# A change to a kernel

A Trainium2 kernel in Tile. Each change is traced through the code before it is run; then its result is given, and at the end why.

## The inputs

From the reference program:

~~~python
D_MODEL = 1024
BATCH = 1
SEQ = 1024
DEPTH = 1
CHUNK = 64
Q_BLOCK = 128
EPS = 1e-6
MAX_STREAM_OFFSET = 4096
D_RNN = D_MODEL
LRU_BLOCK_W = 256
LRU_BLOCKS = D_RNN // LRU_BLOCK_W
CONV_W = 4
LRU_C = 8.0
MLA_HEADS = 16
V_HEAD = D_MODEL // MLA_HEADS
QK_NOPE = 64
QK_ROPE = 32
QK_HEAD = QK_NOPE + QK_ROPE
Q_LORA = 768
KV_LORA = 256
ROPE_THETA = 10000.0
N_BRANCH = 2
IN_SPLITS = (D_RNN, D_RNN, Q_LORA, KV_LORA, QK_ROPE, N_BRANCH * D_MODEL)
D_IN = sum(IN_SPLITS)
N_GROUPS = 4
EXPERTS_PER_GROUP = 8
N_EXPERTS = N_GROUPS * EXPERTS_PER_GROUP
TOP_K = 2
D_EXPERT = 256
MOE_BLOCK = 128
kernel_name = "hybrid_rglru_mla_hiermoe_block"
~~~

The reference program's inputs, by name, type and shape:

~~~text
x: float32 [1, 1024, 1024]
positions: int32 [1, 1024]
norm_mix_g: float32 [1, 1024]
w_in: float32 [1, 1024, 5152]
conv_w: float32 [1, 4, 1024]
conv_b: float32 [1, 1024]
lru_wa: float32 [1, 4, 256, 256]
lru_ba: float32 [1, 1024]
lru_wx: float32 [1, 4, 256, 256]
lru_bx: float32 [1, 1024]
lru_lambda: float32 [1, 1024]
q_a_g: float32 [1, 768]
w_uq: float32 [1, 768, 1536]
kv_a_g: float32 [1, 256]
w_ukv: float32 [1, 256, 2048]
q_norm_g: float32 [1, 96]
k_norm_g: float32 [1, 96]
w_out: float32 [1, 1024, 1024]
norm_ffn_g: float32 [1, 1024]
router_group_w: float32 [1, 1024, 4]
router_group_b: float32 [1, 4]
router_expert_w: float32 [1, 1024, 32]
router_expert_b: float32 [1, 32]
w_gate: float32 [1, 32, 1024, 256]
w_up: float32 [1, 32, 1024, 256]
w_down: float32 [1, 32, 256, 1024]
~~~

## The kernel

This version passes the check below. Parts that the changes do not touch are left out, as marked.

~~~python
# ... lines 1 to 4 stand in the diff
from concourse import mybir
from concourse.masks import make_identity
from concourse._compat import with_exitstack
F32 = mybir.dt.float32
F32R = mybir.dt.float32r
BF16 = mybir.dt.bfloat16
I32 = mybir.dt.int32
AF = mybir.ActivationFunctionType
OP = mybir.AluOpType
AX = mybir.AxisListType
PSUM = bass.MemoryType.PSUM
P = 128
T = 1024
D = 1024
NT = T // P
KD = D // P
QL, KVL = 768, 256
H, DN, DR, DV = 16, 64, 32, 64
DQ = DN + DR
NG, EG = 4, 8
NE = NG * EG
DE = 256
EPS = 1e-6
C_X, C_G, C_Q, C_KV, C_PE, C_GA, C_GB = 0, 1024, 2048, 2816, 3072, 3104, 4128
HG = 4
NEG = -1.0e30
OOB = 1 << 20
@with_exitstack
def block_kernel(ctx: ExitStack, tc, a, out, dbg=None):
    nc = tc.nc
    V, S, G, TE = nc.vector, nc.scalar, nc.gpsimd, nc.tensor
# ... lines 36 to 38 left out
    def bcast_row(ap1, n):
        return bass.AP(tensor=ap1.tensor, offset=ap1.offset, ap=[[0, P], [1, n]])
    cst = ctx.enter_context(tc.tile_pool(name="cst", bufs=1))
    dram = ctx.enter_context(tc.tile_pool(name="dram", bufs=1, space=bass.MemoryType.DRAM))
    a_d = dram.tile([D, T], F32, name="a_d")
    b_d = dram.tile([D, T], F32, name="b_d")
    q_d = dram.tile([T, H * DQ], F32, name="q_d")
    k_d = dram.tile([T, H * DN], F32, name="k_d")
    v_d = dram.tile([T, H * DV], F32, name="v_d")
    r_d = dram.tile([H // 2, 4, 512], F32, name="r_d")
    xs = dram.tile([T, D], F32, name="xs")
    table = dram.tile([T * NE, 2], I32, name="table")
    ident = cst.tile([P, P], F32)
# ... lines 52 to 57 stand in the diff
        n = int(np.prod(shape))
        view = lambda t: t if len(shape) == 1 else t.rearrange("p (a b) -> p a b", a=shape[0])
        gi = pool.tile([P, n], I32, tag=f"rsi{n}", name="rs_i")
        tt = pool.tile([P, n], F32, tag=f"rst{n}", name="rs_t")
# ... lines 62 to 74 stand in the diff
        if cp[0] % 2:
            S.copy(dst, src)
        else:
            V.tensor_copy(dst, src)
    slots = []
    def add_slots(n, **kw):
        for _ in range(n):
            slots.append(ctx.enter_context(tc.tile_pool(name=f"slot{len(slots)}", bufs=1, reuse_waits="tile", **kw)))
    def new(i, dt=F32):
        return slots[i].tile([P, 1024], dt, tag=f"s{i}", name=f"s{i}")
    add_slots(11)
    up = tc.alloc_tile_pool(name="up", bufs=1, reuse_waits="tile")
    uh = [up.tile([P, KD, 512], F32R, name=f"uh{i}") for i in range(2)]
    ul = [up.tile([P, KD, 512], F32R, name=f"ul{i}") for i in range(2)]
    psW = ctx.enter_context(tc.tile_pool(name="psW", bufs=3, space=PSUM))
    banks = [0, 4]
    def bank2(nm="ps"):
        banks[0] += 1
        if banks[0] % banks[1] == 0:
            return psW.tile([P, 2, 512], F32, tag="po", name=nm, bufs=1)
        return psW.tile([P, 2, 512], F32, tag="ps", name=nm)
    def bank(nm="ps"):
        return bank2(nm)[:, 0]
    w_in_v = w_in.rearrange("(k p) f -> p k f", p=P)
    w_wa, w_wx = a["lru_wa"][0], a["lru_wx"][0]
    turn, raws = [0, 0], [3]
    def raw_tile():
        turn[0] += 1
        return new(turn[0] % raws[0])
    def hl_tile():
# ... lines 105 to 180 stand in the diff
    r0 = 0
    for nm, n in (("conv_w", 32), ("conv_b", 8), ("lru_ba", 8), ("lru_bx", 8), ("lru_lambda", 8),
                  ("q_a_g", 6), ("kv_a_g", 2), ("norm_ffn_g", 8)):
        src = a[nm][0]
        if nm == "conv_w":
            src = src.rearrange("c (k p) -> (c k) p", p=P)
        else:
            src = src.rearrange("(k p) -> k p", p=P)
        nc.scalar.dma_start(prow[r0:r0 + n, :], src)
        rows[nm] = r0
        r0 += n
    for nm in ("q_norm_g", "k_norm_g"):
# ... lines 193 to 215 left out
    rk = cst.tile([P, NT, H], F32)
    def decay_consts(w0):
        lam = pcol[:, rows["lru_lambda"]:rows["lru_lambda"] + 8]
        ab, z, s1, s2, pl = (w0.tile([P, 8], F32, name=f"dc{i}") for i in range(5))
        V.scalar_tensor_tensor(ab, lam, -1.0, lam, op0=OP.mult, op1=OP.min)
        S.activation(z, ab, AF.Exp)
        V.tensor_scalar(s1, z, 2.0, None, op0=OP.add)
        V.reciprocal(s1, s1)
        V.tensor_tensor(s1, s1, z, op=OP.mult)
        V.tensor_tensor(s2, s1, s1, op=OP.mult)
# ... lines 226 to 229 left out
        V.tensor_tensor(pl, pl, s1, op=OP.mult)
        V.tensor_scalar(ab, lam, -1.0, 0.0, op0=OP.mult, op1=OP.max)
        V.scalar_tensor_tensor(sp4, pl, 2.0, ab, op0=OP.mult, op1=OP.add)
        V.tensor_scalar(sp4, sp4, 4.0, None, op0=OP.mult)
# ... lines 234 to 242 left out
        for i, nm in enumerate(("q_norm_g", "k_norm_g")):
# ... lines 244 to 282 left out
    with tc.tile_pool(name="wD", bufs=1, side="right", reuse_waits="tile") as wD:
        big = lambda tag, bufs=1, n=T, dt=F32: wD.tile([P, n], dt, tag=tag, name=tag, bufs=bufs)
        for fp in range(4):
# ... lines 286 to 310 left out
            for j in range(2):
# ... lines 312 to 327 left out
                av, a2, hh, gg = big("av"), big("a2"), big("hh"), big("gg")
# ... lines 329 to 335 left out
                V.tensor_tensor_scan(hh, av, a2, initial=0.0, op0=OP.mult, op1=OP.add)
                proj_ft(C_G + P * ft, lambda ps: S.activation(gg, ps, AF.Gelu_apprx_tanh))
                V.tensor_tensor(gg, hh, gg, op=OP.mult)
# ... lines 339 to 341 left out
                rope_tables(wD)
    lp = tc.alloc_tile_pool(name="lp", bufs=1, side="right", reuse_waits="tile")
    ch = lp.tile([P, 8, T], F32R, name="ch")
# ... lines 345 to 352 stand in the diff
                g1 = col("q_a_g", ft) if ft < 6 else col("kv_a_g", ft - 6)
                if ft in (0, 6):
                    S.activation(sacc[w], ps, AF.Square)
                else:
                    sq = wB.tile([P, T], F32, tag="sq", name="sq")
                    S.activation(sq, ps, AF.Square)
                    V.tensor_tensor(sacc[w], sacc[w], sq, op=OP.add)
                S.activation(ch[:, ft], ps, AF.Copy, scale=g1)
                V.scalar_tensor_tensor(cl[:, ft], ps, g1, ch[:, ft].bitcast(F32), op0=OP.mult, op1=OP.subtract)
            proj_ft(C_Q + P * ft, ev)
# ... lines 363 to 369 stand in the diff
                t1 = wB.tile([P, NT, DR], F32, name="t1", bufs=1)
                V.tensor_tensor(kpeR, kp, tC[:, 1], op=OP.mult)
                V.tensor_tensor(t1[:, :, :16], kp[:, :, 16:], tS[:, 1, :, :16], op=OP.mult)
                V.tensor_tensor(t1[:, :, 16:], kp[:, :, :16], tS[:, 1, :, 16:], op=OP.mult)
                V.tensor_tensor(kpeR, kpeR, t1, op=OP.add)
            if ft in (7, 5):
                w, n, dst = (1, KVL, rkv) if ft == 7 else (0, QL, rq)
# ... lines 377 to 392 left out
        st = raw_tile().rearrange("p (k f) -> p k f", k=2)
        nc.sync.dma_start(st, a["w_ukv"][0].rearrange("(k p) f -> p k f", p=P)[:, :, g * 512:(g + 1) * 512])
        wh, wl = (new(i, F32R).rearrange("p (k f) -> p k f", k=2) for i in ((9, 10) if g % 2 == 0 else (7, 8)))
# ... lines 396 to 409 left out
        wh, wl = ukv[g]
# ... lines 411 to 435 left out
    def queries(g, hb, wC, between=lambda: None):
# ... lines 437 to 475 left out
    YR, AD, BD, RB, RR = 13, 14, 15, 16, 0
# ... lines 477 to 498 left out
        G.affine_select(out=t, in_=t, compare_op=OP.not_equal, fill=val, base=-r, pattern=[[-1, NT], [0, 64]],
                        channel_multiplier=1)
# ... lines 501 to 504 left out
    G.affine_select(out=ck, in_=ck, compare_op=OP.is_gt, fill=1.0, base=R1, pattern=[[0, T]], channel_multiplier=-1)
# ... lines 506 to 535 left out
        src = loaded.pop((pp, j, w))
        hi, lo = sets[pp % 2][j][2 * w:2 * w + 2]
        pt = bank2("ptq").rearrange("p h (c t) -> p (h c) t", c=4)[:DQ]
        for i in range(NT):
            TE.transpose(pt[:, i], src[:, i], ident)
        pt = pt.rearrange("p i t -> p (i t)")
# ... lines 542 to 544 left out
        ps = bank2("psm")
# ... lines 546 to 558 left out
        pt = bank2("ptm")
# ... lines 560 to 573 left out
        ps = bank2("pss")
# ... lines 575 to 587 left out
    po = {}
# ... lines 589 to 591 left out
            po[pp] = psW.tile([P, 2, 512], F32, tag="po", name="po", bufs=1)
# ... lines 593 to 605 left out
    def finish1(pp):
        yr, ad, bd = new(YR), new(AD), new(BD)
# ... lines 608 to 611 left out
    def finish2(pp):
        ps = bank2("psn")[:, 0]
        for j in range(2):
            for hf in range(2):
                g = 2 * j + hf
                TE.matmul(ps[32 * g:32 * g + 32], ones[:, :32], acc[pp, j][:, hf * 512:(hf + 1) * 512],
                          start=True, stop=True, tile_position=(0, 32 * g))
        rr, rb_ = new(RR)[:, :512], new(RB)
        V.reciprocal(rr, ps)
        nc.sync.dma_start(r_d[pp], rr[0:P:32])
        for j in range(2):
# ... lines 623 to 633 stand in the diff
        if hf == 0:
            last["t"] = [new(i) for i in (9, 10, 25, 26)]
            nc.sync.dma_start(last["t"][1], a_d[pp * P:(pp + 1) * P, :])
            nc.sync.dma_start(last["t"][2], b_d[pp * P:(pp + 1) * P, :])
        sl = slice(hf * 512, (hf + 1) * 512)
        yr, ad, bd, rc = (t[:, sl] for t in last["t"])
        ps = bank("psn")
        for j in range(2):
            TE.matmul(ps[j * DV:(j + 1) * DV], ones[:, :DV], acc[pp, j][:, sl], start=True, stop=True,
                      tile_position=(0, j * DV))
# ... lines 644 to 650 stand in the diff
        if c < 2:
            for w in (1, 0):
                turn_head(pp, c, w)
                if pp + 1 < NP:
                    load_qk(pp + 1, c, w)
        elif c < 4:
# ... lines 657 to 664 left out
    with tc.tile_pool(name="wC", bufs=2, side="right", reuse_waits="tile") as wC:
# ... lines 666 to 672 left out
        V.tensor_tensor(ssk, ssk, sspe.unsqueeze(2).to_broadcast([P, NT, H]), op=OP.add)
        flat = lambda t: t.rearrange("p i h -> p (i h)")
        norm_scale(flat(rk), flat(ssk), [NT * H], wC)
    with tc.tile_pool(name="wC", bufs=2, side="right", reuse_waits="tile") as wC:
        between = {(3, 0): lambda: ahead(0, 4), (3, 1): lambda: ahead(0, 5)}
        for g in range(4):
            for hb in range(2):
# ... lines 680 to 682 left out
                if g == 1:
                    for w in (1, 0):
                        load_qk(0, hb, w)
                    for w in (1, 0):
                        turn_head(0, hb, w)
                elif g == 2:
                    ahead(0, 2 + hb)
    lp.release()
# ... lines 691 to 698 stand in the diff
            load_qk(1, j, w)
    load_v(0)
    prev = None
    for pp in range(NP):
        for c in range(NT):
            pTs = [scores(pp, c, j) for j in range(2)]
            ahead(pp + 1, c)
            if prev is not None:
                attend(*prev)
            prev = (pp, c, pTs)
# ... lines 709 to 716 left out
            if pp == NP - 1:
                if c == 2:
                    load_wo(0)
                elif c == 4:
                    finish_half(0)
# ... lines 722 to 737 stand in the diff
        nc.sync.dma_start(wr[:, :, NG:], a["router_expert_w"][0].rearrange("(k p) f -> p k f", p=P))
        r0 = rows["norm_ffn_g"]
# ... lines 740 to 809 stand in the diff
        G.tensor_tensor(xn, xn, gffn, op=OP.mult)
        nc.sync.dma_start(xs[i * P:(i + 1) * P, :], xn)
# ... lines 812 to 824 stand in the diff
        for k in range(4):
            TE.matmul(pl, xT[:, k, :], wr[:, 4 * c + k, :], start=(k == 0), stop=(k == 3))
        if c == 0:
# ... lines 828 to 895 stand in the diff
            h1.append(new(H1[i]))
            nc.sync.dma_start(h1[i], x[i * P:(i + 1) * P, :])
    load_h(range(4))
    finish_half(1)
    load_h(range(4, NT))
    router_consts()
# ... lines 902 to 951 stand in the diff
            for k in range(KD):
                TE.transpose(pt[:, k, :], xgv[:, k, :], ident)
            xh, xl = (k3(new(i, F32R)) for i in XTM[n % 2])
            split(xh, xl, pt)
            return xh, xl
        def gate_up(xp, hl):
            xh, xl = xp
            pp = bank2("pg")
            pg = pp[:, 0].rearrange("p (u f) -> p u f", u=2)
            for u in range(2):
                for k in range(KD):
# ... lines 963 to 969 stand in the diff
        def turn_h(pp, hb):
            hbv = hb.rearrange("p (c k) -> p k c", k=2)
# ... lines 972 to 988 stand in the diff
                for g2, s2 in scat:
# ... lines 990 to 1030 stand in the diff
        "router_group_w", "router_group_b", "router_expert_w", "router_expert_b", "w_gate", "w_up", "w_down"]
def kernel(**inputs):
    import concourse.bacc as _bacc
    import concourse.tile as _tile
    from concourse.bass_utils import run_bass_kernel_spmd as _run
# ... lines 1036 to 1046 left out
~~~

## The check

Each version is built for the chip and then run in the instruction-level simulator with its race detector on. The run must end, and the outputs must be finite and agree with the reference within bounds. A version can fail by a data race, a semaphore race, a deadlock, NaN or inf, wrong values, a read of memory that it has not written, or a refusal by the build. The simulator fills memory that was never written with NaN and refuses most reads of bytes that still belong to an earlier tile. Tile gives a tile its slot at its first write; tiles of one tag take their slots in the order in which the code first writes them, while other ready work may be reordered; a deadlock over slots is found when the kernel is built. The race detector takes semaphore waits and drains, with what follows from them, as order. Queue order serves between TensorE's matmuls and transposes, except in the row-tile case below; on another engine it does not order a compute instruction's write after an earlier compute instruction's read, whatever the distance. It also counts as data races, when nothing orders them, two engines on one PSUM bank and 32-partition quadrant, reads included; two matmuls from different row tiles of one tiling mode into one bank and quadrant; and two Pool instructions in which different Q7 cores both read or both write the same 16 partitions, the cores being counted from each operand's start partition. A wait on an engine's compute instruction covers its earlier compute instructions. Most reads of SBUF or PSUM bytes last written under another tensor's name are refused, padding included.

## Change 1, to the kernel above

~~~diff
--- before.py
+++ after.py
@@ -1,4 +1,5 @@
 import math
+from collections import deque
 from contextlib import ExitStack
 import numpy as np
 import concourse.bass as bass
@@ -52,6 +53,7 @@
     make_identity(nc, ident)
     magic = cst.tile([P, 128], I32)
     G.memset(magic, 0x5F3759DF + 1)
+    fold = cst.tile([P, DR], F32)
     ones = cst.tile([P, P], F32)
     G.memset(ones, 1.0)
     def rsqrt(dst, src, shape, pool):
@@ -62,13 +64,19 @@
         g3, t, y = view(gi), view(tt), view(gi.bitcast(F32))
         V.tensor_scalar(g3, src.bitcast(I32), 1, -1, op0=OP.arith_shift_right, op1=OP.bitwise_xor)
         V.tensor_tensor(gi, gi, magic[:, :n], op=OP.add)
+        if n == 1:
+            hs = pool.tile([P, 1], F32, tag="rsh", name="rs_h")
+            V.tensor_scalar(hs, src, -0.5, None, op0=OP.mult)
+            for it in range(3):
+                V.scalar_tensor_tensor(t, y, y, hs, op0=OP.mult, op1=OP.mult)
+                V.scalar_tensor_tensor(dst if it == 2 else y, t, 1.5, y, op0=OP.add, op1=OP.mult)
+            return
         for it in range(3):
             V.tensor_tensor(t, y, y, op=OP.mult)
             V.scalar_tensor_tensor(t, t, -0.5, src, op0=OP.mult, op1=OP.mult)
             V.scalar_tensor_tensor(dst if it == 2 else y, t, 1.5, y, op0=OP.add, op1=OP.mult)
-    def split(hi, lo, src):
-        S.copy(hi, src)
-        V.tensor_tensor(lo, src, hi.bitcast(F32), op=OP.subtract)
+    def split(hi, lo, src, by=V):
+        return S.copy(hi, src), by.tensor_tensor(lo, src, hi.bitcast(F32), op=OP.subtract)
     cp = [0]
     def evac(dst, src):
         cp[0] += 1
@@ -105,76 +113,92 @@
         turn[1] += 1
         return new(3 + turn[1] % 4, F32R), new(7 + turn[1] % 4, F32R)
     begun = {}
-    def proj_weights(c0, m=P):
-        st = raw_tile()[:, :KD * m].rearrange("p (k f) -> p k f", k=KD)
-        nc.sync.dma_start(st, w_in_v[:, :, c0:c0 + m])
-        wh, wl = (t[:, :KD * m].rearrange("p (k f) -> p k f", k=KD) for t in hl_tile())
-        split(wh, wl, st)
+    def proj_weights(c0, by=V):
+        st = raw_tile().rearrange("p (k f) -> p k f", k=KD)
+        nc.sync.dma_start(st, w_in_v[:, :, c0:c0 + P])
+        wh, wl = (t.rearrange("p (k f) -> p k f", k=KD) for t in hl_tile())
+        split(wh, wl, st, by)
         return wh, wl
+    def proj_part(ps, w, hf, sl):
+        wh, wl = w
+        for n, (l, r) in enumerate(((wh, uh[hf]), (wl, uh[hf]), (wh, ul[hf]))):
+            for k in range(KD):
+                TE.matmul(ps[:, hf, sl], l[:, k], r[:, k, sl], start=(n == 0 and k == 0), stop=(n == 2 and k == KD - 1))
     def proj_half(ps, w, hf):
         wh, wl = w
         for k in range(KD):
             TE.matmul(ps[:, hf], wh[:, k], uh[hf][:, k], start=(k == 0), stop=False)
             TE.matmul(ps[:, hf], wh[:, k], ul[hf][:, k], start=False, stop=False)
             TE.matmul(ps[:, hf], wl[:, k], uh[hf][:, k], start=False, stop=(k == KD - 1))
-    def proj_ft(c0, done, m=P):
+    def proj_ft(c0, done):
         if c0 in begun:
             ps, w = begun.pop(c0)
+            proj_part(ps, w, 1, slice(256, 512))
         else:
-            w = proj_weights(c0, m)
-            ps = bank2()[:m]
+            w = proj_weights(c0)
+            ps = bank2()
             proj_half(ps, w, 0)
-        proj_half(ps, w, 1)
+            proj_half(ps, w, 1)
         done(ps.rearrange("p h t -> p (h t)"))
     with tc.tile_pool(name="wA", bufs=4, side="right", reuse_waits="tile") as wA:
         gmix = wA.tile([P, D], F32, name="gmix", bufs=1)
-        xts, ss, rs = {}, {}, {}
+        xts, rs = {}, {}
         def load_x(i):
             xts[i] = wA.tile([P, D], F32, tag="xt", name="xt")
             nc.sync.dma_start(xts[i], x[i * P:(i + 1) * P, :])
-        def prepare(g):
-            ss[g] = wA.tile([P, 2], F32, tag="ss", name="ss")
-            rs[g] = wA.tile([P, 2], F32, tag="rs", name="rs")
-            for q in range(2):
-                i = 2 * g + q
-                xn = wA.tile([P, D], F32, tag="xn", name="xn")
-                S.activation(xn, xts[i], AF.Square, accum_out=ss[g][:, q:q + 1])
-                xns[i] = xn
-            V.tensor_scalar(ss[g], ss[g], 1.0 / D, EPS, op0=OP.mult, op1=OP.add)
-            rsqrt(rs[g], ss[g], [2], wA)
-        def turn_tile(i, pt, pool=False):
-            xn, r = xns[i], rs[i // 2][:, i % 2:i % 2 + 1]
-            if pool:
-                done = S.activation(xn, xts[i], AF.Copy, scale=r)
+        def prepare(i):
+            ss, rs[i] = (wA.tile([P, 1], F32, tag=nm, name=nm) for nm in ("ss", "rs"))
+            xns[i] = wA.tile([P, D], F32, tag="xn", name="xn")
+            S.activation(xns[i], xts[i], AF.Square, scale=D ** -0.5, accum_out=ss)
+            V.tensor_scalar(ss, ss, EPS, None, op0=OP.add)
+            rsqrt(rs[i], ss, [1], wA)
+        def turn_tile(i, tag):
+            xn, r = xns[i], rs[i]
+            if i % 2 and i > 3:
+                S.activation(xn, xts[i], AF.Copy, scale=r)
                 G.tensor_tensor(xn, xn, gmix, op=OP.mult)
             else:
-                done = V.scalar_tensor_tensor(xn, xts[i], r, gmix, op0=OP.mult, op1=OP.mult)
+                V.scalar_tensor_tensor(xn, xts[i], r, gmix, op0=OP.mult, op1=OP.mult)
             hh, ii = divmod(i, 4)
+            pt = psW.tile([P, 2, 512], F32, tag=tag, name="pt", bufs=1 if tag == "po" else 3)
             pt = pt.rearrange("p h (c t) -> p (h c) t", c=4)
             for k in range(KD):
                 TE.transpose(pt[:, k], xn[:, k * P:(k + 1) * P], ident)
             split(uh[hh][:, :, ii * P:(ii + 1) * P], ul[hh][:, :, ii * P:(ii + 1) * P], pt)
-            return done
+        def begin(c0, by):
+            begun[c0] = [None, proj_weights(c0, by=by)]
+        def start_part(c0, q):
+            if begun[c0][0] is None:
+                begun[c0][0] = psW.tile([P, 2, 512], F32, tag="ps", name="pp")
+            proj_part(*begun[c0], q // 2, slice(256 * (q % 2), 256 * (q % 2) + 256))
         xns = {}
+        first = (C_X, C_X + P, C_GA)
         load_x(0)
-        nc.scalar.dma_start(gmix, bcast_row(a["norm_mix_g"], D))
-        for i in range(1, 4):
-            load_x(i)
-        prepare(0)
-        prepare(1)
-        for i in range(4):
-            scaled = turn_tile(i, psW.tile([P, 2, 512], F32, tag="ps", name="pt"), i % 2 == 1)
-        for c0 in (C_X, C_X + P, C_GA):
-            with tc.issue_after(scaled.ins):
-                begun[c0] = psW.tile([P, 2, 512], F32, tag="ps", name="pp"), proj_weights(c0)
+        load_x(1)
+        nc.sync.dma_start(gmix, bcast_row(a["norm_mix_g"], D))
+        for i in range(2):
+            prepare(i)
+        begin(first[0], G)
+        for i in range(2):
+            turn_tile(i, "ps")
+            load_x(2 + i)
+        for i in range(2, 4):
+            prepare(i)
+        begin(first[1], G)
+        begin(first[2], V)
         for i in range(4, NT):
             load_x(i)
-        prepare(2)
-        prepare(3)
-        for i in range(4, NT):
-            turn_tile(i, psW.tile([P, 2, 512], F32, tag="po", name="pt", bufs=1), i % 2 == 1)
-        for ps, w in begun.values():
-            proj_half(ps, w, 0)
+        for q in range(3):
+            for n, c0 in enumerate(first):
+                start_part(c0, q)
+                if n < 2:
+                    turn_tile(2 * q + 2 + n, "po")
+            if q < 2:
+                for i in range(2):
+                    prepare(2 * q + 4 + i)
+    V.tensor_tensor(fold, ident[:, :DR], ident[:, DR:2 * DR], op=OP.add)
+    for g in range(2, 4):
+        V.tensor_tensor(fold, fold, ident[:, g * DR:(g + 1) * DR], op=OP.add)
     rows = {}
     prow = cst.tile([P, P], F32)
     G.memset(prow, 0.0)
@@ -345,8 +369,17 @@
     cl = lp.tile([P, 8, T], F32R, name="cl")
     with tc.tile_pool(name="wB", bufs=2, side="right", reuse_waits="tile") as wB:
         sacc = [wB.tile([P, T], F32, name=f"sa{w}", bufs=1) for w in range(2)]
-        kpT = wB.tile([DR, T], F32, name="kpT", bufs=1)
-        proj_ft(C_PE, lambda ps: S.copy(kpT, ps), m=DR)
+        kpT = wB.tile([P, T], F32, name="kpT", bufs=1)
+        wpe = raw_tile()[:, :KD * DR].rearrange("p (k f) -> p k f", k=KD)
+        nc.sync.dma_start(wpe, w_in_v[:, :, C_PE:C_PE + DR])
+        ps = bank2()
+        for hf in range(2):
+            for j in range(2):
+                for n, r in enumerate((uh, ul)):
+                    for g in range(4):
+                        TE.matmul(ps[32 * g:32 * g + 32, hf], wpe[:, 2 * g + j], r[hf][:, 2 * g + j].bitcast(F32),
+                                  start=(j == 0 and n == 0), stop=(j == 1 and n == 1), tile_position=(0, 32 * g))
+        S.copy(kpT, ps.rearrange("p h t -> p (h t)"))
         for ft in (6, 7, 0, 1, 2, 3, 4, 5):
             def ev(ps):
                 w = 0 if ft < 6 else 1
@@ -363,7 +396,7 @@
             if ft == 7:
                 kp = bank("kp").rearrange("p (i d) -> p i d", d=DR)[:, :NT]
                 for i in range(NT):
-                    TE.transpose(kp[:, i], kpT[:, i * P:(i + 1) * P], ident[:DR, :DR])
+                    TE.matmul(kp[:, i], kpT[:, i * P:(i + 1) * P], fold, start=True, stop=True)
                 ksq = wB.tile([P, NT, DR], F32, name="ksq", bufs=1)
                 S.activation(ksq, kp, AF.Square)
                 V.tensor_reduce(sspe, ksq, axis=AX.X, op=OP.add)
@@ -623,11 +656,14 @@
             nc.sync.dma_start(rb_[j * DV:(j + 1) * DV],
                               r_d[pp, 2 * j:2 * j + 2].rearrange("a t -> (a t)").partition_broadcast(DV))
         fin[pp].append(rb_)
+    def merge(pp, tiles, y, ad):
+        for n, i in enumerate(tiles):
+            V.tensor_tensor(mT[i][:, pp], y[:, n * P:(n + 1) * P], ad[:, n * P:(n + 1) * P], op=OP.add)
     def finish3(pp):
         yr, ad, bd, rb_ = fin.pop(pp)
         V.tensor_tensor(yr, yr, rb_, op=OP.mult)
         V.scalar_tensor_tensor(yr, bd, 1.0, yr, op0=OP.add, op1=OP.mult)
-        V.tensor_tensor(mT[:, pp, :], yr, ad, op=OP.add)
+        merge(pp, range(NT), yr, ad)
     last = {}
     def finish_half(hf):
         pp = NP - 1
@@ -644,7 +680,7 @@
         V.reciprocal(rc, ps)
         V.tensor_tensor(yr, po[pp][:, hf], rc, op=OP.mult)
         V.scalar_tensor_tensor(yr, bd, 1.0, yr, op0=OP.add, op1=OP.mult)
-        V.tensor_tensor(mT[:, pp, sl], yr, ad, op=OP.add)
+        merge(pp, range(4 * hf, 4 * hf + 4), yr, ad)
     def ahead(pp, c):
         if pp >= NP:
             return
@@ -691,8 +727,8 @@
     rp.release()
     banks[1] = 1 << 30
     add_slots(12)
-    mp = tc.alloc_tile_pool(name="mp", bufs=1, side="right", reuse_waits="tile")
-    mT = mp.tile([P, KD, T], F32, name="mT")
+    add_slots(9, side="right")
+    mT = [new(39 + i).rearrange("p (k t) -> p k t", k=KD) for i in range(NT)]
     make_set(1)
     for j in range(2):
         for w in range(2):
@@ -722,16 +758,20 @@
     attend(*prev)
     k3 = lambda t: t.rearrange("p (k t) -> p k t", k=KD)
     H1, MH, ML = (27, 29, 30, 28, 9, 10, 25, 26), (37, 35), (38, 36)
-    GF, XN, XT = 13, (14, 15), (16, 0)
+    GF, XN, XT = 13, (14, 15), 16
     hp = tc.alloc_tile_pool(name="hp", bufs=1, reuse_waits="tile")
     idx = hp.tile([P, NE, 2], I32, name="idx")
     nblk = hp.tile([P, NE + 1], I32, name="nblk")
+    vals = hp.tile([P, NT, 2, 2], F32, name="vals")
+    rank8 = hp.tile([P, NT, 2], F32, name="rank8")
+    gi8 = hp.tile([P, NT], F32, name="gi8")
+    ei8 = hp.tile([P, NT, 2], F32, name="ei8")
     wE1 = tc.alloc_tile_pool(name="wE1", bufs=1, reuse_waits="tile")
     wE = tc.alloc_tile_pool(name="wE", bufs=2, reuse_waits="tile")
     wr = wE1.tile([P, KD, NG + NE], F32, name="wr")
     rb = wE1.tile([P, NG + NE], F32, name="rb")
     io = wE1.tile([P, EG], F32, name="io")
-    tid = wE1.tile([P, NT], I32, name="tid")
+    io128 = wE1.tile([P, P], F32, name="io128")
     striu = wE1.tile([P, P], F32, name="striu")
     def router_consts():
         nc.sync.dma_start(wr[:, :, :NG], a["router_group_w"][0].rearrange("(k p) f -> p k f", p=P))
@@ -740,70 +780,76 @@
         V.tensor_tensor(wr, wr, pcol[:, r0:r0 + KD].unsqueeze(2).to_broadcast([P, KD, NG + NE]), op=OP.mult)
         for nm, lo, n in (("router_group_b", 0, NG), ("router_expert_b", NG, NE)):
             nc.sync.dma_start(rb[:, lo:lo + n], bcast_row(a[nm], n))
-        fill = new(31, I32)[:, :T * NE // P * 2]
-        G.memset(fill, 0)
-        G.memset(fill.rearrange("p (f o) -> p f o", o=2)[:, :, 0], OOB)
-        nc.sync.dma_start(table.rearrange("(p f) o -> p (f o)", p=P), fill)
         G.iota(io, pattern=[[1, EG]], base=-64, channel_multiplier=0, allow_small_or_imprecise_dtypes=True)
-        G.iota(tid, pattern=[[P, NT]], base=0, channel_multiplier=1)
+        G.iota(io128, pattern=[[1, P]], base=0, channel_multiplier=0, allow_small_or_imprecise_dtypes=True)
+        for q in range(2):
+            G.iota(vals[:, :, q, 0], pattern=[[P, NT]], base=-OOB, channel_multiplier=1, allow_small_or_imprecise_dtypes=True)
         G.affine_select(out=striu, in_=ones, compare_op=OP.is_gt, fill=0.0, base=0,
                         pattern=[[1, P]], channel_multiplier=-1)
-    def out_part(n, i, c):
+    def out_part(n, i, c, between):
         mh, ml = k3(new(MH[n % 2], F32R)), k3(new(ML[n % 2], F32R))
-        split(mh, ml, mT[:, :, i * P:(i + 1) * P])
+        split(mh, ml, mT[i])
         u = bank2("ph")
         for k in range(KD):
+            if k == 3:
+                q = between()
             for m, (l, r) in enumerate(((mh, 0), (mh, 1), (ml, 0))):
                 TE.matmul(u[:, 0], l[:, k], wo[c][k // 2][r][:, k % 2], start=(k == 0 and m == 0),
                           stop=(k == KD - 1 and m == 2))
         h = h1[i][:, c * 512:(c + 1) * 512]
         V.scalar_tensor_tensor(h, u[:, 0], 0.5, h, op0=OP.mult, op1=OP.add)
-        return i, c, u
-    used = [0]
-    GU = ((17, 18, 19, 20), (23, 24, 1, 2), (27, 29, 30, 28), (9, 10, 3, 4))
-    DN_ = ((21, 22), (31, 32), (33, 34), (5, 6), (47, 48))
-    HL = (7, 8, 11, 12, 39, 40, 41, 42, 43, 44, 45, 46)
-    YT, XTM = (16, 0), ((35, 36), (37, 38))
+        return (i, c, u), q
+    free = deque([31, 32, 33, 34, 47, 0, 1, 2, 39, 40, 27, 41, 29, 42, 30, 43, 28, 44, 9, 45, 10, 46, 7, 8, 11, 12, 26])
+    HL, HD = (17, 18, 19, 20, 21, 22, 23, 24), (3, 4, 5, 6)
+    YT, XTM = (16, 48), ((35, 36), (37, 38))
     order = [g * EG + j for j in range(EG) for g in range(NG)]
-    def load_expert(e):
-        w6 = [new(i) for i in GU[used[0] % len(GU)] + DN_[used[0] % len(DN_)]]
-        used[0] += 1
-        if isinstance(e, int):
-            g_, u_, d_ = (a[nm][0, e] for nm in ("w_gate", "w_up", "w_down"))
+    ws = {}
+    def load_part(n, e, q):
+        src = a[("w_gate", "w_up", "w_down")[q // 2]][0]
+        src = src[e] if isinstance(e, int) else src[bass.ds(e, 1)].rearrange("o a b -> (o a) b")
+        slot = free.popleft()
+        t = new(slot)
+        if q < 4:
+            nc.sync.dma_start(t.rearrange("p (k f) -> p k f", k=4),
+                              src.rearrange("(p k) f -> p k f", k=KD)[:, 4 * (q % 2):4 * (q % 2) + 4])
         else:
-            g_, u_, d_ = (a[nm][0, bass.ds(e, 1)].rearrange("o a b -> (o a) b") for nm in ("w_gate", "w_up", "w_down"))
-        gv, uv = (t.rearrange("(p k) f -> p k f", k=KD) for t in (g_, u_))
-        dv = d_.rearrange("(p k) f -> p k f", k=2)
-        for q in range(2):
-            nc.sync.dma_start(w6[q].rearrange("p (k f) -> p k f", k=4), gv[:, 4 * q:4 * q + 4])
-            nc.sync.dma_start(w6[2 + q].rearrange("p (k f) -> p k f", k=4), uv[:, 4 * q:4 * q + 4])
-        for q in range(2):
-            nc.sync.dma_start(w6[4 + q], dv[:, q])
-        return w6
-    ahead_w = []
+            nc.sync.dma_start(t, src.rearrange("(p k) f -> p k f", k=2)[:, q - 4])
+        ws.setdefault(n, {})[q] = slot, t
+    todo = [(n - q // 4, q) for n in range(NE + 1) for q in range(6) if 0 <= n - q // 4 < NE]
+    def load_parts(count):
+        for _ in range(min(count, len(todo))):
+            n, q = todo.pop(0)
+            load_part(n, order[n], q)
+    due = {0: 3, 1: 3, 2: 2, 8: 5, 9: 1, 10: 2, 11: 2, 12: 2, 13: 2, 14: 2, 15: 2, 16: 5}
+    hi_turn, last_split, hl = [0], [], {}
+    def weights(w6, by=V):
+        parts = []
+        for q in range(4):
+            hi, lo = (new(HL[(hi_turn[0] + m) % len(HL)], F32R) for m in range(2))
+            hi_turn[0] += 2
+            slot, raw = w6.pop(q)
+            last_split[:] = split(hi, lo, raw, by)
+            free.append(slot)
+            parts.append((hi.rearrange("p (k f) -> p k f", k=4), lo.rearrange("p (k f) -> p k f", k=4)))
+        return parts
     ss8 = wE1.tile([P, NT, 2], F32, name="ss8")
     rs8 = wE1.tile([P, NT], F32, name="rs8")
     lg8 = wE1.tile([P, NT, NG + NE], F32, name="lg8")
     acum = [None]
-    marks = []
-    def small(nm, sh, dt=F32):
-        t = wE.tile([P, 2] + sh, dt, tag=nm, name=nm)
-        return lambda B: t[:, :B]
-    def first_max(src, B, n, tag):
-        m, ti, ix, oh = (small(tag + q, sh)(B) for q, sh in (("m", []), ("t", [n]), ("i", []), ("o", [n])))
+    def small(nm, sh, bufs=2):
+        return wE.tile([P] + sh, F32, tag=nm, name=nm, bufs=bufs)
+    def first_max(src, n, tag, ix):
+        m, ti, oh = small(tag + "m", [1]), small(tag + "t", [n]), small(tag + "o", [n])
         V.tensor_reduce(m, src, axis=AX.X, op=OP.max)
-        ib = io[:, :n].unsqueeze(1).to_broadcast([P, B, n])
-        V.tensor_tensor(ti, src, m.unsqueeze(2).to_broadcast([P, B, n]), op=OP.is_ge)
-        V.tensor_tensor(ti, ti, ib, op=OP.mult)
+        V.scalar_tensor_tensor(ti, src, m, io[:, :n], op0=OP.is_ge, op1=OP.mult)
         V.tensor_reduce(ix, ti, axis=AX.X, op=OP.min)
-        V.tensor_tensor(oh, ib, ix.unsqueeze(2).to_broadcast([P, B, n]), op=OP.is_equal)
-        return m, ix, oh
+        V.tensor_scalar(oh, io[:, :n], ix, None, op0=OP.is_equal)
+        return m, oh
     xns = [None, None]
     def norm(i):
         h = h1[i]
         ms = wE.tile([P, 1], F32, tag="ms", name="ms")
-        V.scalar_tensor_tensor(ms, ss8[:, i, 0:1], D * EPS, ss8[:, i, 1:2], op0=OP.add, op1=OP.add)
-        V.tensor_scalar(ms, ms, 1.0 / D, None, op0=OP.mult)
+        V.scalar_tensor_tensor(ms, ss8[:, i, 0:1], EPS, ss8[:, i, 1:2], op0=OP.add, op1=OP.add)
         rsqrt(rs8[:, i:i + 1], ms, [1], wE)
         xn = xns[i % 2] = new(XN[i % 2])
         S.activation(xn, h, AF.Copy, scale=rs8[:, i:i + 1])
@@ -812,13 +858,13 @@
         nc.sync.dma_start(out[0, i * P:(i + 1) * P, :], h)
     def turn_half(n, i, c, u):
         h = h1[i][:, c * 512:(c + 1) * 512]
-        xT = new(XT[n % 2])[:, :512].rearrange("p (k t) -> p k t", k=4)
+        t = new(XT)
+        xT, sq = t[:, :512].rearrange("p (k t) -> p k t", k=4), t[:, 512:]
         pt = u[:, 1].rearrange("p (k t) -> p k t", k=4)
         for k in range(4):
             TE.transpose(pt[:, k, :], h[:, k * P:(k + 1) * P], ident)
+        S.activation(sq, h, AF.Square, scale=D ** -0.5, accum_out=ss8[:, i, c:c + 1])
         S.copy(xT, pt)
-        sq = wE.tile([P, 512], F32, tag="sq", name="sq", bufs=1)
-        S.activation(sq, h, AF.Square, accum_out=ss8[:, i, c:c + 1])
         return i, c, xT, u
     def logits(i, c, xT, u):
         pl = u[:, 0, :NG + NE]
@@ -828,68 +874,62 @@
             V.tensor_copy(lg8[:, i], pl)
         else:
             V.tensor_tensor(lg8[:, i], pl, lg8[:, i], op=OP.add)
-    def route(ts):
-        B = len(ts)
-        pr = psW.tile([P, 2, 512], F32, tag="po", name="pr", bufs=1)[:, 0, :NE * B].rearrange("p (b e) -> p b e", e=NE)
-        tl = lambda nm, sh, dt=F32: small(nm, sh, dt)(B)
-        lg = tl("lg", [NG + NE])
-        for b, i in enumerate(ts):
-            V.scalar_tensor_tensor(lg[:, b], lg8[:, i], rs8[:, i:i + 1], rb, op0=OP.mult, op1=OP.add)
-        gm, gi, go = first_max(lg[:, :, :NG], B, NG, "g")
-        t32 = tl("t32", [NG, EG])
-        V.tensor_tensor(t32, lg[:, :, NG:].rearrange("p b (g e) -> p b g e", g=NG),
-                        go.unsqueeze(3).to_broadcast([P, B, NG, EG]), op=OP.mult)
-        ein = tl("ein", [EG])
-        V.tensor_reduce(ein, t32.rearrange("p b g e -> p b e g"), axis=AX.X, op=OP.add)
-        m1, i1, o1 = first_max(ein, B, EG, "a")
-        e2 = tl("e2", [EG])
+    pz = []
+    def route(i, before=None):
+        if not pz:
+            pz.append(psW.tile([P, 2, 512], F32, tag="po", name="pr", bufs=1))
+        pr, slot = pz[0][:, 0, i * NE:(i + 1) * NE], pz[0][:, 1, :2 * NE]
+        lg = small("lg", [NG + NE])
+        V.scalar_tensor_tensor(lg, lg8[:, i], rs8[:, i:i + 1], rb, op0=OP.mult, op1=OP.add)
+        gm, go = first_max(lg[:, :NG], NG, "g", gi8[:, i:i + 1])
+        t32, ein, e2 = small("t32", [NG, EG]), small("ein", [EG]), small("e2", [EG])
+        V.tensor_tensor(t32, lg[:, NG:].rearrange("p (g e) -> p g e", g=NG),
+                        go.unsqueeze(2).to_broadcast([P, NG, EG]), op=OP.mult)
+        if before is not None:
+            place(*before)
+        V.tensor_reduce(ein, t32.rearrange("p g e -> p e g"), axis=AX.X, op=OP.add)
+        m1, o1 = first_max(ein, EG, "a", ei8[:, i, 0:1])
         V.scalar_tensor_tensor(e2, o1, -3.0e38, ein, op0=OP.mult, op1=OP.add)
-        m2, i2, o2 = first_max(e2, B, EG, "b")
-        A = [tl(f"A{q}", [NG, EG]) for q in range(2)]
+        m2, o2 = first_max(e2, EG, "b", ei8[:, i, 1:2])
+        A = small("A", [2, NG, EG])
         for q, o in enumerate((o1, o2)):
-            V.tensor_tensor(A[q], go.unsqueeze(3).to_broadcast([P, B, NG, EG]),
-                            o.unsqueeze(2).to_broadcast([P, B, NG, EG]), op=OP.mult)
-        A = [t.rearrange("p b g e -> p b (g e)") for t in A]
-        As = tl("As", [NE])
-        V.tensor_tensor(As, A[0], A[1], op=OP.add)
-        for b in range(B):
-            TE.matmul(pr[:, b], striu, As[:, b], start=True, stop=(acum[0] is None))
-            if acum[0] is not None:
-                TE.matmul(pr[:, b], ones, acum[0], start=False, stop=True)
-                nacc = wE.tile([P, NE], F32, tag="acum", name="acum", bufs=3)
-                V.tensor_tensor(nacc, acum[0], As[:, b], op=OP.add)
-                acum[0] = nacc
-            else:
-                acum[0] = As[:, b]
-        ent = wE.tile([P, 2, 2, 2], I32, tag="ent", name="ent")[:, :, :B]
-        cf = ent.bitcast(F32)
+            V.tensor_tensor(A[:, q], go.unsqueeze(2).to_broadcast([P, NG, EG]),
+                            o.unsqueeze(1).to_broadcast([P, NG, EG]), op=OP.mult)
+        A = A.rearrange("p q g e -> p q (g e)")
+        stage = (i, slot, A, pr)
+        As = small("As", [NE])
+        V.tensor_tensor(As, A[:, 0], A[:, 1], op=OP.add)
+        TE.matmul(pr, striu, As, start=True, stop=(acum[0] is None))
+        if acum[0] is not None:
+            TE.matmul(pr, ones, acum[0], start=False, stop=True)
+            nacc = wE.tile([P, NE], F32, tag="acum", name="acum", bufs=3)
+            V.tensor_tensor(nacc, acum[0], As, op=OP.add)
+            acum[0] = nacc
+        else:
+            acum[0] = As
+        ex, pg = small("ex", [NG]), small("pg", [1])
+        V.tensor_scalar(ex, lg[:, :NG], gm, None, op0=OP.subtract)
+        S.activation(ex, ex, AF.Exp, accum_out=pg)
+        V.tensor_tensor(m2, m2, m1, op=OP.subtract)
+        tail_act.append(S.activation(m2, m2, AF.Exp))
+        V.scalar_tensor_tensor(pg, m2, 1.0, pg, op0=OP.add, op1=OP.mult)
+        V.reciprocal(vals[:, i, 0, 1:2], pg)
+        V.tensor_tensor(vals[:, i, 1, 1:2], vals[:, i, 0, 1:2], m2, op=OP.mult)
+        return stage
+    def place(i, slot, A, pr):
+        put_ = small("put", [2, NE, 2], 1)
         for q in range(2):
-            G.tensor_copy(ent[:, q, :, 0], tid[:, ts[0]:ts[0] + B])
-        ex = tl("ex", [NG])
-        V.tensor_tensor(ex, lg[:, :, :NG], gm.unsqueeze(2).to_broadcast([P, B, NG]), op=OP.subtract)
-        S.activation(ex, ex, AF.Exp)
-        pg = tl("pg", [])
-        V.tensor_reduce(pg, ex, axis=AX.X, op=OP.add)
-        V.tensor_tensor(m2, m2, m1, op=OP.subtract)
-        S.activation(m2, m2, AF.Exp)
-        V.scalar_tensor_tensor(pg, m2, 1.0, pg, op0=OP.add, op1=OP.mult)
-        V.reciprocal(cf[:, 0, :, 1], pg)
-        V.tensor_tensor(cf[:, 1, :, 1], cf[:, 0, :, 1], m2, op=OP.mult)
-        V.tensor_scalar(gi, gi, float(EG), 64.0 * (EG + 1), op0=OP.mult, op1=OP.add)
-        for q, ii in enumerate((i1, i2)):
-            V.tensor_tensor(ii, ii, gi, op=OP.add)
-            ra = tl(f"ra{q}", [NE])
-            V.tensor_tensor(ra, A[q], pr, op=OP.mult)
-            rk = tl(f"rk{q}", [])
-            V.tensor_reduce(rk, ra, axis=AX.X, op=OP.add)
-            ad = tl(f"ad{q}", [], I32)
-            V.scalar_tensor_tensor(ad, rk, float(NE), ii, op0=OP.mult, op1=OP.add)
-            for b in range(B):
-                st = G.indirect_dma_start(out=table[:, :], out_offset=bass.IndirectOffsetOnAxis(ap=ad[:, b:b + 1], axis=0),
-                                          in_=ent[:, q, b], in_offset=None)
-                for s2 in marks:
-                    tc.declare_no_dep(st.ins, s2.ins, reason="every place in the table is written once")
-                marks.append(st)
+            V.tensor_tensor(put_[:, q], A[:, q].unsqueeze(2).to_broadcast([P, NE, 2]),
+                            vals[:, i, q].unsqueeze(1).to_broadcast([P, NE, 2]), op=OP.mult)
+        at = [small(f"at{q}", [P], 1) for q in range(2)]
+        for q in range(2):
+            V.scalar_tensor_tensor(small("ra", [NE]), A[:, q], 1.0, pr, op0=OP.mult, op1=OP.mult,
+                                   accum_out=rank8[:, i, q:q + 1])
+        for q in range(2):
+            V.tensor_scalar(at[q], io128, rank8[:, i, q:q + 1], None, op0=OP.is_equal)
+            TE.matmul(slot, at[q], put_[:, q].rearrange("p e o -> p (e o)"), start=(i == 0 and q == 0),
+                      stop=(i == NT - 1 and q == 1))
+        return slot.rearrange("p (e o) -> p e o", o=2)
     h1 = []
     def load_h(ts):
         for i in ts:
@@ -902,50 +942,42 @@
     gffn = new(GF)
     nc.sync.dma_start(gffn, bcast_row(a["norm_ffn_g"], D))
     units = [(i, c) for c in range(2) for i in range(NT)]
-    q1, q2 = None, None
-    for n in range(len(units) + 2):
+    q1, staged, tail_act = None, None, []
+    for n in range(len(units) + 1):
+        turned = lambda: turn_half(n, *q1) if q1 is not None else None
+        q3, q2 = out_part(n, *units[n], turned) if n < len(units) else (None, turned())
         if q2 is not None:
+            if q2[1] == 1:
+                norm(q2[0])
             logits(*q2)
-        q3 = out_part(n, *units[n]) if n < len(units) else None
         if n == 1:
             load_wo(1)
-        if n in (NT, NT + 1):
-            ahead_w.append(load_expert(order[len(ahead_w)]))
-        if q2 is not None and q2[1] == 1:
-            i = q2[0]
-            norm(i)
-            if i in (1, 3, 5):
-                route((i - 1, i))
-            elif i > 5:
-                route((i,))
-        q1, q2 = q3, turn_half(n, *q1) if q1 is not None else None
+        if n == NT:
+            hl[0] = weights(ws[0], G)
+            free.rotate(4)
+        load_parts(due.get(n, 0))
+        if q2 is not None and q2[1] == 1 and q2[0] > 0:
+            staged = route(q2[0] - 1, staged)
+        q1 = q3
+    slot = place(*route(NT - 1, staged))
+    routed = V.tensor_scalar(idx[:, :, 0], slot[:, :, 0], float(OOB), None, op0=OP.add)
+    S.copy(idx[:, :, 1].bitcast(F32), slot[:, :, 1])
     pc = bank("pc")
     TE.matmul(pc[:, :NE], ones, acum[0], start=True, stop=True)
     V.tensor_scalar(nblk[:, :NE], pc[:, :NE], float(P - 1), None, op0=OP.add)
     V.tensor_scalar(nblk[:, :NE], nblk[:, :NE], 7, 0, op0=OP.arith_shift_right, op1=OP.bitwise_or)
     V.tensor_reduce(nblk[:, NE:], nblk[:, :NE], axis=AX.X, op=OP.max)
-    nc.sync.dma_start(idx, table[0:P * NE].rearrange("(s e) o -> s e o", e=NE))
     if "h1" in dbg:
         nc.sync.dma_start(dbg["h1"], out[0])
-    xgs = [gffn, xns[0], xns[1], h1[6], h1[7]]
+    xgs = [gffn, xns[0], xns[1], h1[6]]
     wE.release()
     wE1.release()
-    mp.release()
-    add_slots(10, side="right")
+    add_slots(1, side="right")
     with tc.tile_pool(name="wM", bufs=2, reuse_waits="tile") as wM:
         def gather(xg, ix):
             G.indirect_dma_start(out=xg, out_offset=None, in_=xs[:, :],
                                  in_offset=bass.IndirectOffsetOnAxis(ap=ix[:, 0:1], axis=0),
                                  bounds_check=T - 1, oob_is_err=False)
-        hi_turn = [0]
-        def weights(w6):
-            hl = []
-            for q in range(4):
-                hi, lo = (new(HL[(hi_turn[0] + m) % len(HL)], F32R) for m in range(2))
-                hi_turn[0] += 2
-                split(hi, lo, w6[q])
-                hl.append((hi.rearrange("p (k f) -> p k f", k=4), lo.rearrange("p (k f) -> p k f", k=4)))
-            return hl
         def turn_x(n, xg):
             xgv = xg.rearrange("p (c k) -> p k c", k=KD)
             pt = bank2("pt").rearrange("p h (c t) -> p (h c) t", c=4)
@@ -963,7 +995,7 @@
                     wh, wl = (t[:, k % 4] for t in hl[2 * u + k // 4])
                     for m, (l, r) in enumerate(((xh, wh), (xh, wl), (xl, wh))):
                         TE.matmul(pg[:, u], l[:, k], r, start=(k == 0 and m == 0), stop=(k == KD - 1 and m == 2))
-            hb = wM.tile([P, DE], F32, tag="hb", name="hb")
+            hb = wM.tile([P, DE], F32, tag="hb", name="hb", bufs=1)
             S.activation(hb, pg[:, 0], AF.Silu)
             V.tensor_tensor(hb, hb, pg[:, 1], op=OP.mult)
             return pp, hb
@@ -972,17 +1004,35 @@
             pt = pp[:, 1].rearrange("p (c t) -> p c t", c=4)
             for k in range(2):
                 TE.transpose(pt[:, k, :], hbv[:, k, :], ident)
-            hT = wM.tile([P, 2, P], F32, tag="hT", name="hT")
-            V.tensor_copy(hT, pt[:, :2, :])
-            return hT
+            hh, hl_ = (wM.tile([P, 2, P], F32R, tag=f"hT{q}", name="hT", bufs=1) for q in range(2))
+            split(hh, hl_, pt[:, :2, :])
+            return hh, hl_
         scat = []
-        def down(n, hT, w6, ix, grp=None):
+        def split_down(w6, hds):
+            wd = []
+            for k in range(2):
+                hi, lo = new(hds[2 * k], F32R), new(hds[2 * k + 1], F32R)
+                slot, raw = w6.pop(4 + k)
+                split(hi, lo, raw, G if k else V)
+                free.append(slot)
+                wd.append((hi, lo))
+            return wd
+        def down(n, hT, wd, ix, grp=None, mid=None):
+            hh, hl_ = hT
             yt = new(YT[n % len(YT)])
             py = psW.tile([P, 2, 512], F32, tag="po", name="py", bufs=1)
+            r = None
             for hf in range(2):
                 for k in range(2):
-                    TE.matmul(py[:, hf], hT[:, k, :], w6[4 + k][:, hf * 512:(hf + 1) * 512], start=(k == 0), stop=(k == 1))
-            S.activation(yt, py.rearrange("p h t -> p (h t)"), AF.Copy, scale=ix[:, 1:2].bitcast(F32))
+                    for m, (l, w) in enumerate(((hh, 0), (hh, 1), (hl_, 0))):
+                        TE.matmul(py[:, hf], l[:, k, :], wd[k][w][:, hf * 512:(hf + 1) * 512],
+                                  start=(k == 0 and m == 0), stop=(k == 1 and m == 2))
+                if n == NE - 1:
+                    S.activation(yt[:, hf * 512:(hf + 1) * 512], py[:, hf], AF.Copy, scale=ix[:, 1:2].bitcast(F32))
+                elif hf == 0 and mid is not None:
+                    r = mid()
+            if n < NE - 1:
+                S.activation(yt, py.rearrange("p h t -> p (h t)"), AF.Copy, scale=ix[:, 1:2].bitcast(F32))
             st = G.indirect_dma_start(out=out[0], out_offset=bass.IndirectOffsetOnAxis(ap=ix[:, 0:1], axis=0),
                                       in_=yt, in_offset=None, bounds_check=T - 1, oob_is_err=False, compute_op=OP.add)
             if grp is not None:
@@ -990,41 +1040,70 @@
                     if g2 != grp:
                         tc.declare_no_dep(st.ins, s2.ins, reason="a token is in one group")
                 scat.append((grp, st))
-        ws = dict(enumerate(ahead_w))
+            return r
         def fetch(e):
             if e < NE:
-                if e not in ws:
-                    ws[e] = load_expert(order[e])
                 gather(xgs[e % len(xgs)], idx[:, order[e]])
+        load_parts(len(free))
         for e in range(4):
             fetch(e)
         xp = {0: turn_x(0, xgs[0])}
-        hl = {0: weights(ws[0])}
         xp[1] = turn_x(1, xgs[1])
         prev = None
         for e in range(NE):
             pp, hb = gate_up(xp.pop(e), hl.pop(e))
             if e + 2 < NE:
                 xp[e + 2] = turn_x(e + 2, xgs[(e + 2) % len(xgs)])
-            if e + 1 < NE:
+            if e == 0:
+                with tc.issue_after(routed.ins), tc.issue_after(tail_act[-1].ins):
+                    hl[1] = weights(ws[1])
+            elif e + 1 < NE:
                 hl[e + 1] = weights(ws[e + 1])
+            load_parts(len(free))
             fetch(e + 4)
+            hT = None
+            late = e >= 30
+            if late:
+                with tc.issue_after(last_split[0].ins), tc.issue_after(last_split[1].ins):
+                    wd = split_down(ws[e], [free.popleft() for _ in range(4)])
             if prev is not None:
-                down(*prev)
-            prev = (e, turn_h(pp, hb), ws.pop(e), idx[:, order[e]], order[e] // EG)
-        down(*prev)
+                n, h0, wd0 = prev
+                hT = down(n, h0, wd0, idx[:, order[n]], order[n] // EG, mid=lambda: turn_h(pp, hb))
+            else:
+                hT = turn_h(pp, hb)
+            if not late:
+                wd = split_down(ws[e], HD)
+            load_parts(len(free))
+            prev = (e, hT, wd)
+        down(NE - 1, hT, wd, idx[:, order[NE - 1]], order[NE - 1] // EG)
         nmax = nc.values_load(nblk[0:1, NE:NE + 1], min_val=1, max_val=T // P)
         with tc.If(nmax > 1):
+            fill = new(YT[0], I32)[:, :T * NE // P * 2]
+            G.memset(fill, 0)
+            G.memset(fill.rearrange("p (f o) -> p f o", o=2)[:, :, 0], OOB)
+            nc.sync.dma_start(table.rearrange("(p f) o -> p (f o)", p=P), fill)
+            ent = wM.tile([P, NT, 2, 2], I32, name="ent", bufs=1)
+            V.tensor_scalar(ent[:, :, :, 0], vals[:, :, :, 0], float(OOB), None, op0=OP.add)
+            V.tensor_copy(ent[:, :, :, 1].bitcast(F32), vals[:, :, :, 1])
+            V.tensor_scalar(gi8, gi8, float(EG), 64.0 * (EG + 1), op0=OP.mult, op1=OP.add)
+            V.tensor_tensor(ei8, ei8, gi8.unsqueeze(2).to_broadcast([P, NT, 2]), op=OP.add)
+            place = wM.tile([P, NT, 2], I32, name="place", bufs=1)
+            V.scalar_tensor_tensor(place, rank8, float(NE), ei8, op0=OP.mult, op1=OP.add)
+            for i in range(NT):
+                for q in range(2):
+                    G.indirect_dma_start(out=table[:, :], out_offset=bass.IndirectOffsetOnAxis(ap=place[:, i, q:q + 1], axis=0),
+                                         in_=ent[:, i, q], in_offset=None)
             with tc.For_i(0, NE) as ev:
                 nb = nc.values_load(nblk[0:1, bass.ds(ev, 1)], min_val=0, max_val=T // P)
                 with tc.For_i(1, nb) as bv:
                     i2 = wM.tile([P, 2], I32, tag="i2", name="i2")
                     tv = table.rearrange("(b s e) o -> b e s o", s=P, e=NE)
                     nc.sync.dma_start(i2, tv[bass.ds(bv, 1), bass.ds(ev, 1)].rearrange("b e s o -> (b e s) o"))
-                    w6 = load_expert(ev)
+                    for q in range(6):
+                        load_part(NE, ev, q)
                     gather(xgs[0], i2)
-                    pp, hb = gate_up(turn_x(0, xgs[0]), weights(w6))
-                    down(0, turn_h(pp, hb), w6, i2)
+                    pp, hb = gate_up(turn_x(0, xgs[0]), weights(ws[NE]))
+                    down(0, turn_h(pp, hb), split_down(ws[NE], HD), i2)
     hp.release()
 _INS = ["x", "positions", "norm_mix_g", "w_in", "conv_w", "conv_b", "lru_wa", "lru_ba", "lru_wx", "lru_bx",
         "lru_lambda", "q_a_g", "w_uq", "kv_a_g", "w_ukv", "q_norm_g", "k_norm_g", "w_out", "norm_ffn_g",
~~~

### Trace

1. Diff in order.
- `fold` [P,32] in `cst`; `rsqrt` gains an n==1 path with tag `rsh`; `split` takes an engine and returns its two instructions.
- `proj_weights` and `proj_part` work in 256-column parts; the start phase is per tile (`prepare(i)`, `start_part`), tags `ps`, `po`, `xt`, `rs`.
- C_PE becomes column-tiled matmuls into `kpT` [P,T], folded by a matmul.
- `mT` becomes slots 39..46; `add_slots(9)` replaces `mp`.
- `hp` gains `vals`, `rank8`, `gi8`, `ei8`; `wE1` gains `io128`.
- Weights go through the deque `free`, `load_part`, `due`; HL is 17..24, HD 3..6.
- Routing is per tile, and `place` builds `idx` by matmul in the `po` tile.
- Expert loop: split down weights, `mid`, `late`. The overflow table moves into the `If`.

2. `rsqrt`, n==1: t = y·y·hs with hs = -0.5·src, then (t+1.5)·y: the same Newton step. `Square` with scale D^-0.5 accumulates the mean, so adding EPS alone is right, both in `prepare` and in `norm` (two halves plus EPS).

3. Start phase, PSUM. Turns 0 and 1 take two `ps` tiles. The three `pp` tiles come at their first matmul: the first takes the third slot, the others wait for turns 0 and 1, both earlier in the code. q=0 covers columns 0:256 of half 0 (tiles 0,1); turns 2,3; q=1 covers 256:512; turns 4,5; q=2 covers half 1, 0:256; turns 6,7; `proj_ft` does 256:512. Does the second `start=True` in a bank harm the first part? The Trainium skill's PSUM page says `first_mm` clears bits, not data, and the first part has finished its 24 matmuls.

4. `xt` has 4 buffers. `load_x(6)` is written before `turn_tile(2)`, which still reads tile 2. The slot comes at the first write and the release waits for every accessor. `turn_tile(2)` needs `rs[2]`, `gmix` and PSUM, all from earlier code, so the load merely waits. `rs[i+4]` follows turn i.

5. C_PE: out `ps[32*g:32*g+32, hf]`, K=128, row position 0, column 32g, k=2g+j covering 0..7. Each g owns a quadrant, so its `start` clears only its own bits. There is one row tile, so the row-tile collision does not arise. `kpT` has 128 partitions written; `fold[p,d]` is 1 where p%32==d, so `kpT`ᵀ·`fold` sums the four groups. Operands are F32 on both sides. Closed.

6. `mT`: `mT[i][:, pp]` is [P,128]. `finish_half(hf)` passes 512-wide halves with tiles 4hf..4hf+3 and n=0..3. The former last `add_slots(10)` served names up to 48, so 39 slots stand before; 39..47 now exist, and 48 after `add_slots(1)`.

7. Space while routing: 48 slots are 192 KiB against 188 before. `wE` loses `sq` (2 KiB) and the paired batches, and gains put/at0/at1 (1.5 KiB). In the expert phase the slot count is again 49 and hb/hT falls from 4 to 3 KiB. The `cst` total is partly left out, so no exact sum can be formed; the net growth is about 2 KiB in a phase that, by the printed sizes, ends near 200 KiB before `cst`.

8. `free` by hand. n=0: 31,32,33; n=1: 34,47,0; n=2: 1,2. These eight parts are e0 q0-3 and e1 q0-3. n=8: `weights(ws[0], G)` returns 31..34, `rotate(4)` puts them first, and the load takes 31,32,33,34,39. Slot 39 is mT[0], last split in out_part(8). n=9: 40 (mT[1], last at n=9). n=10: 27 and 41; h1[0] had `norm(0)` at n=9. n=15: 10 and 46; mT[7] ends there. n=16: 7,8,11,12,26; `norm(7)` precedes. That is 31 parts, leaving `free` empty. The slots of `load_wo` are on lines left out; nothing printed contradicts 17..24 being dead at n=8.

9. Do parts arrive on time? `weights(e+1)` needs 6(e+1)+2 parts; 31+6e are there. At e=0: 8 ≤ 31; at e=15: 98 ≤ 121; the total of 192 is exhausted during e=26. At e=30 the deque holds over 20 slots, so four `popleft` calls succeed twice, and the overflow body still finds six.

10. `turn_half` now runs inside `out_part` with one slot 16. Its `xT` is read by `logits` in the same trip, before the next `new(XT)`. `sq` takes the other half. Its transposes go to u of the previous unit, another bank than the open group. At n=16 `turned()` serves unit 15.

11. Routing. At q2[0]=1 comes route(0), at 7 route(6); afterwards route(7) places 6, then place(7). A has two buffers, with A[i-1] read before A[i] is written. pr_i lies in bank 0 of `po`, `slot` in bank 1; `slot` starts only at i=0,q=0 and stops at i=7,q=1, and no other matmul starts in that bank meanwhile. `at[p,s]` is (s==rank), `put_` holds id-2^20 and the coefficient; (rank, expert) is unique, so each sum has one nonzero term. Empty places give 0+OOB, skipped by the bound; ranks above 127 match no column, as intended. First-write check: `vals[...,0]` by iota, `vals[...,1]` in route(i), before place(i). `idx` is fully written by V and S. Does `accum_out` with op1=mult sum? The Trainium skill does not say; the printed code uses it as a sum, and the one-hot row needs one.

12. Expert loop. HL has eight slots and each `weights` uses eight: hl[e+1] waits for gate_up(e), earlier in the code. HD: down(e-1) precedes split_down(e); the late ones take other slots. Four `xgs`: fetch(e+4) writes xgs[e%4] after turn_x(e).

13. `mid`: `turn_h` opens new `hT0`/`hT1` (bufs=1) between the two halves of down, while h0 is still read by the hf=1 matmuls. Cycle? The transposes write `pp[:,1]` and need no hT slot; the S copy waits for the hf=1 matmuls; those need only h0 and wd. The next `yt` activation needs `py`. No edge runs back, so ready PE work proceeds. `hb` is read by that `turn_h` before the next gate_up.

14. Engines: G's splits touch SBUF only and start at partition 0. `hT` splits read PSUM on S and V. The last down reads py half 0 while PE writes half 1: another bank. Overflow: 8g-512+576+(e-64) gives 8g+e; the `place` function is rebound only after its last call.

15. Forecast: no fault follows from the printed lines. The riskiest access is the single-buffered `hT` write inside `mid`, closed by the release waiting on all accessors while hf=1 needs only h0 and wd. The left-out `load_wo` slots and the `cst` total remain as residual risk. A pass is expected.

Verdict before the run: it passes the check (chance of passing: 75 in 100).

### Result

The version passed the check.

## Why change 1 passed

A near version deadlocked:

~~~text
DeadlockException: Deadlock detected!
Tile s20_9116 (needed by I-9118, InstTensorTensor from kernel.py::78) is waiting for a slot of tag 's20' (without tag= or offset=, a tile's tag is its name) of pool 'slot20' (bufs=1); all of that tag's slots are held by s20_7960.
Tile s19_9112 (needed by I-9114, InstTensorTensor from kernel.py::78) is waiting for a slot of tag 's19' (without tag= or offset=, a tile's tag is its name) of pool 'slot19' (bufs=1); all of that tag's slots are held by s19_7958.
[cut]
~~~

From that version to this one (the hunks that bear on the fault; 8 others are left out):

~~~diff
--- before.py
+++ after.py
@@ -798,19 +800,14 @@
         V.scalar_tensor_tensor(h, u[:, 0], 0.5, h, op0=OP.mult, op1=OP.add)
         return (i, c, u), q
-    used = [0]
-    RING = (31, 32, 33, 34, 47, 0, 17, 18, 19, 20, 21, 22, 1, 2, 23, 24, 39, 40, 27, 41, 29, 42, 30, 43, 28, 44, 9, 45, 10, 46,
-            7, 8, 26)
-    HL, HD = (3, 4, 5, 6), (11, 12)
+    free = deque([31, 32, 33, 34, 47, 0, 1, 2, 39, 40, 27, 41, 29, 42, 30, 43, 28, 44, 9, 45, 10, 46, 7, 8, 11, 12, 26])
+    HL, HD = (17, 18, 19, 20, 21, 22, 23, 24), (3, 4, 5, 6)
     YT, XTM = (16, 48), ((35, 36), (37, 38))
     order = [g * EG + j for j in range(EG) for g in range(NG)]
-    ws, where = {}, {}
-    def again(t):
-        return new(where[id(t)], F32R)
+    ws = {}
     def load_part(n, e, q):
         src = a[("w_gate", "w_up", "w_down")[q // 2]][0]
         src = src[e] if isinstance(e, int) else src[bass.ds(e, 1)].rearrange("o a b -> (o a) b")
-        slot = RING[used[0] % len(RING)]
+        slot = free.popleft()
         t = new(slot)
-        used[0] += 1
         if q < 4:
             nc.sync.dma_start(t.rearrange("p (k f) -> p k f", k=4),
@@ -818,6 +815,5 @@
         else:
             nc.sync.dma_start(t, src.rearrange("(p k) f -> p k f", k=2)[:, q - 4])
-        ws.setdefault(n, {})[q] = t
-        where[id(t)] = slot
+        ws.setdefault(n, {})[q] = slot, t
     todo = [(n - q // 4, q) for n in range(NE + 1) for q in range(6) if 0 <= n - q // 4 < NE]
     def load_parts(count):
@@ -825,5 +821,16 @@
             n, q = todo.pop(0)
             load_part(n, order[n], q)
-    due = {0: 3, 1: 3, 8: 5, 9: 5, 10: 2, 11: 2, 12: 2, 13: 2, 14: 2, 15: 2, 16: 5}
+    due = {0: 3, 1: 3, 2: 2, 8: 5, 9: 1, 10: 2, 11: 2, 12: 2, 13: 2, 14: 2, 15: 2, 16: 5}
+    hi_turn, last_split, hl = [0], [], {}
+    def weights(w6, by=V):
+        parts = []
+        for q in range(4):
+            hi, lo = (new(HL[(hi_turn[0] + m) % len(HL)], F32R) for m in range(2))
+            hi_turn[0] += 2
+            slot, raw = w6.pop(q)
+            last_split[:] = split(hi, lo, raw, by)
+            free.append(slot)
+            parts.append((hi.rearrange("p (k f) -> p k f", k=4), lo.rearrange("p (k f) -> p k f", k=4)))
+        return parts
     ss8 = wE1.tile([P, NT, 2], F32, name="ss8")
     rs8 = wE1.tile([P, NT], F32, name="rs8")
@@ -969,13 +979,4 @@
                                  in_offset=bass.IndirectOffsetOnAxis(ap=ix[:, 0:1], axis=0),
                                  bounds_check=T - 1, oob_is_err=False)
-        hi_turn, last_split = [0], []
-        def weights(w6):
-            hl = []
-            for q in range(4):
-                hi, lo = new(HL[hi_turn[0] % len(HL)], F32R), again(w6[q])
-                hi_turn[0] += 1
-                last_split[:] = split(hi, lo, w6[q])
-                hl.append((hi.rearrange("p (k f) -> p k f", k=4), lo.rearrange("p (k f) -> p k f", k=4)))
-            return hl
         def turn_x(n, xg):
             xgv = xg.rearrange("p (c k) -> p k c", k=KD)
@@ -1011,6 +1012,8 @@
             wd = []
             for k in range(2):
-                hi, lo = new(hds[k], F32R), again(w6[4 + k])
-                split(hi, lo, w6[4 + k], G if k else V)
+                hi, lo = new(hds[2 * k], F32R), new(hds[2 * k + 1], F32R)
+                slot, raw = w6.pop(4 + k)
+                split(hi, lo, raw, G if k else V)
+                free.append(slot)
                 wd.append((hi, lo))
             return wd
~~~

The place most easily broken is `split`, whose second instruction, `by.tensor_tensor(lo, src, hi.bitcast(F32), op=OP.subtract)`, reads the raw tile and first-writes `lo`.

The near version took `lo` from `again(w6[q])` or `again(w6[4 + k])`, which opens a new tile in the raw tile's own slot. The deciding rule comes from the message and the stated checks: a tile gets its slot at its first write, with bufs=1, and here that slot is held by an earlier tile. The holder frees only after its last reader, which is the waiting subtract itself.

In the near ring, positions 8 and 9 (counted from 0) are slots 19 and 20, which hold expert 0's two down parts. So `s19_7958` and `s20_7960` are likely those raw tiles, and I-9114 and I-9118 the subtracts in `split_down`. The gate and up splits had the same form; the cut list does not show them.

The passing version draws `hi` and `lo` from HL, HD or popped free slots, all distinct from raw. It calls `free.append(slot)` only after the split, so a later load waits on instructions already written. Supply also holds: 31 parts are loaded before the loop, and 6 slots return per expert, so 31+6e parts stand against the 6(e+1)+2 that `weights(ws[e + 1])` needs.

On a chip. No chip run of this version is shown, and a pass in the simulator leaves that open.

The trace in hindsight. The forecast was right. One statement is false, without effect on the verdict: step 1 says that `proj_weights` works in 256-column parts, but it loads and splits a whole 128-column weight block, and only `proj_part` is called on 256-column slices. Steps 8 and 9 decided it: the recount gives 27 initial slots, 31 parts loaded, `free` empty, and 192 parts exhausted during e=26; 23 slots are free when e=30 first pops. Step 12 handles HL and HD reuse, yet no step asked whether `lo` could share its raw tile's slot, which is what the near run broke; step 15 chose `hT` as the riskiest instead. Step 7's "about 2 KiB" was an estimate of the growth, and its total lacked the left-out `cst` lines; step 8 rested on the left-out `load_wo` slots. The pass settles both doubts for the build, and the accumulate behaviour of `accum_out` in the simulator.

To carry over. When a change recycles single-buffer slots by hand, check each instruction that first-writes a tile: it must not read the tile still holding that slot; and if the slot returns to the list only after the last reader is written, a later load waits on instructions already written.
